# S5 output stage: full-width y matmuls, re-layout of the result through a DRAM tile, and token reordering moved to the GLU stage

A Trainium2 kernel in Tile, reviewed for correctness before it was run.

## The reference

~~~python
import math
import jax, jax.numpy as jnp
from jax import lax
import numpy as np
D_MODEL = 2048
BATCH = 1
SEQ = 256
DEPTH = 1
SSM_WIDTH = D_MODEL // 2
SSM_GROUP = 16
SSM_GROUPS = SSM_WIDTH // SSM_GROUP
SSM_STATE = 64
ATTN_WIDTH = D_MODEL - SSM_WIDTH
HEAD_DIM = 128
N_HEADS = ATTN_WIDTH // HEAD_DIM
DILATED_BRANCHES = ((128, 1), (512, 4), (2048, 16))
FFN_HIDDEN = ((8 * D_MODEL + 3 * 256 - 1) // (3 * 256)) * 256
IN_PROJ_WIDTH = SSM_WIDTH + 3 * ATTN_WIDTH
N_MOD = 6
DT_MIN = 1e-3
DT_MAX = 1e-1
NORM_EPS = 1e-6
MASK_VALUE = -1e30
kernel_name = "hybrid_s5_dilated_alibi_block"
def _rms(x, w):
    xf = x.astype(jnp.float32)
    y = xf * lax.rsqrt(jnp.mean(xf * xf, axis=-1, keepdims=True) + NORM_EPS)
    return y * w.astype(jnp.float32)
def _modulate(y, shift, scale):
    return y * (1.0 + scale.astype(jnp.float32)[:, None, :]) + shift.astype(jnp.float32)[:, None, :]
def _complex_linear_combine(e1, e2):
    a1r, a1i, b1r, b1i = e1
    a2r, a2i, b2r, b2i = e2
    ar = a1r * a2r - a1i * a2i
    ai = a1r * a2i + a1i * a2r
    br = a2r * b1r - a2i * b1i + b2r
    bi = a2r * b1i + a2i * b1r + b2i
    return ar, ai, br, bi
def _s5_mixer(u, a_re, a_im, log_dt, b_re, b_im, c_re, c_im, d, w_glu):
    B, S, _ = u.shape
    f32 = jnp.float32
    uf = u.astype(f32).reshape(B, S, SSM_GROUPS, SSM_GROUP)
    a_re = a_re.astype(f32)
    a_im = a_im.astype(f32)
    dt = jnp.exp(log_dt.astype(f32))[:, None]
    mag = jnp.exp(a_re * dt)
    abar_re = mag * jnp.cos(a_im * dt)
    abar_im = mag * jnp.sin(a_im * dt)
    num_re = abar_re - 1.0
    num_im = abar_im
    den = a_re * a_re + a_im * a_im
    z_re = (num_re * a_re + num_im * a_im) / den
    z_im = (num_im * a_re - num_re * a_im) / den
    b_re = b_re.astype(f32)
    b_im = b_im.astype(f32)
    bbar_re = z_re[..., None] * b_re - z_im[..., None] * b_im
    bbar_im = z_re[..., None] * b_im + z_im[..., None] * b_re
    bu_re = jnp.einsum('bsgc,gnc->sbgn', uf, bbar_re)
    bu_im = jnp.einsum('bsgc,gnc->sbgn', uf, bbar_im)
    a_seq_re = jnp.broadcast_to(abar_re[None, None], (S, 1, SSM_GROUPS, SSM_STATE))
    a_seq_im = jnp.broadcast_to(abar_im[None, None], (S, 1, SSM_GROUPS, SSM_STATE))
    _, _, h_re, h_im = lax.associative_scan(
        _complex_linear_combine, (a_seq_re, a_seq_im, bu_re, bu_im), axis=0)
    y = (jnp.einsum('sbgn,gcn->bsgc', h_re, c_re.astype(f32))
         - jnp.einsum('sbgn,gcn->bsgc', h_im, c_im.astype(f32))
         + d.astype(f32) * uf)
    y = jax.nn.gelu(y.reshape(B, S, SSM_WIDTH))
    return y * jax.nn.sigmoid(y @ w_glu.astype(f32))
def _dilated_branch(q, k, v, slopes, window, dilation):
    B, S, H, E = q.shape
    blk = window // dilation
    span = blk * dilation
    s_pad = ((S + span - 1) // span) * span
    pad = s_pad - S
    L = s_pad // dilation
    nb = L // blk
    def strided_blocks(t):
        t = jnp.pad(t, ((0, 0), (0, pad), (0, 0), (0, 0)))
        t = t.reshape(B, L, dilation, H, E).transpose(0, 2, 3, 1, 4)
        return t.reshape(B, dilation, H, nb, blk, E)
    qb, kb, vb = strided_blocks(q), strided_blocks(k), strided_blocks(v)
    def with_prev(t):
        prev = jnp.concatenate([jnp.zeros_like(t[:, :, :, :1]), t[:, :, :, :-1]], axis=3)
        return jnp.concatenate([prev, t], axis=4)
    kc, vc = with_prev(kb), with_prev(vb)
    scores = jnp.einsum('bdhnqe,bdhnke->bdhnqk', qb, kc)
    qi = jnp.arange(blk)[:, None]
    ki = jnp.arange(2 * blk)[None, :]
    dist = qi + blk - ki
    band = (dist >= 0) & (dist <= blk)
    first = (jnp.arange(nb) == 0)[:, None, None]
    valid = band[None] & ~(first & (ki < blk)[None])
    bias = -slopes[:, None, None, None] * (dilation * dist).astype(jnp.float32)[None, None]
    scores = jnp.where(valid, scores + bias, MASK_VALUE)
    m = jnp.max(scores, axis=-1)
    p = jnp.exp(scores - m[..., None])
    l = jnp.sum(p, axis=-1)
    o = jnp.einsum('bdhnqk,bdhnke->bdhnqe', p, vc)
    m = m.reshape(B, dilation, H, L).transpose(0, 3, 1, 2).reshape(B, s_pad, H)[:, :S]
    l = l.reshape(B, dilation, H, L).transpose(0, 3, 1, 2).reshape(B, s_pad, H)[:, :S]
    o = o.reshape(B, dilation, H, L, E).transpose(0, 3, 1, 2, 4).reshape(B, s_pad, H, E)[:, :S]
    return m, l, o
def _dilated_attention(q, k, v, q_norm_w, k_norm_w):
    B, S, _ = q.shape
    q = _rms(q.reshape(B, S, N_HEADS, HEAD_DIM), q_norm_w) * (HEAD_DIM ** -0.5)
    k = _rms(k.reshape(B, S, N_HEADS, HEAD_DIM), k_norm_w)
    v = v.astype(jnp.float32).reshape(B, S, N_HEADS, HEAD_DIM)
    slopes = jnp.exp2(-8.0 * jnp.arange(1, N_HEADS + 1, dtype=jnp.float32) / N_HEADS)
    outs = [_dilated_branch(q, k, v, slopes, w, dl) for (w, dl) in DILATED_BRANCHES]
    ms = jnp.stack([o[0] for o in outs])
    ls = jnp.stack([o[1] for o in outs])
    os_ = jnp.stack([o[2] for o in outs])
    w = jnp.exp(ms - jnp.max(ms, axis=0, keepdims=True))
    num = jnp.sum(w[..., None] * os_, axis=0)
    den = jnp.sum(w * ls, axis=0)
    return (num / den[..., None]).reshape(B, S, ATTN_WIDTH)
def setup_inputs(seed: int = 0) -> dict:
    key = jax.random.key(seed)
    ks = jax.random.split(key, 24)
    f32 = jnp.float32
    nrm = lambda k, shape, s: jax.random.normal(k, shape, f32) * s
    D, G, N, C = D_MODEL, SSM_GROUPS, SSM_STATE, SSM_GROUP
    x = jax.random.normal(ks[0], (BATCH, SEQ, D), f32)
    c = jax.random.normal(ks[1], (BATCH, D), f32)
    w_ada = nrm(ks[2], (DEPTH, D, N_MOD * D), 0.5 * D ** -0.5)
    b_ada = nrm(ks[3], (DEPTH, N_MOD * D), 0.05)
    norm1_w = 1.0 + nrm(ks[4], (DEPTH, D), 0.02)
    w_in = nrm(ks[5], (DEPTH, D, IN_PROJ_WIDTH), D ** -0.5)
    ssm_a_re = -0.5 + nrm(ks[6], (DEPTH, G, N), 0.01)
    ssm_a_im = jnp.pi * jnp.arange(N, dtype=f32)[None, None, :] + nrm(ks[7], (DEPTH, G, N), 0.01)
    ssm_log_dt = jax.random.uniform(ks[8], (DEPTH, G), f32, math.log(DT_MIN), math.log(DT_MAX))
    ssm_b_re = nrm(ks[9], (DEPTH, G, N, C), (2 * C) ** -0.5)
    ssm_b_im = nrm(ks[10], (DEPTH, G, N, C), (2 * C) ** -0.5)
    ssm_c_re = nrm(ks[11], (DEPTH, G, C, N), (2 * N) ** -0.5)
    ssm_c_im = nrm(ks[12], (DEPTH, G, C, N), (2 * N) ** -0.5)
    ssm_d = nrm(ks[13], (DEPTH, G, C), 1.0)
    ssm_w_glu = nrm(ks[14], (DEPTH, SSM_WIDTH, SSM_WIDTH), SSM_WIDTH ** -0.5)
    q_norm_w = 1.0 + nrm(ks[15], (DEPTH, HEAD_DIM), 0.02)
    k_norm_w = 1.0 + nrm(ks[16], (DEPTH, HEAD_DIM), 0.02)
    w_out = nrm(ks[17], (DEPTH, D, D), D ** -0.5)
    norm2_w = 1.0 + nrm(ks[18], (DEPTH, D), 0.02)
    w_ffn_gate = nrm(ks[19], (DEPTH, D, FFN_HIDDEN), D ** -0.5)
    w_ffn_up = nrm(ks[20], (DEPTH, D, FFN_HIDDEN), D ** -0.5)
    w_ffn_down = nrm(ks[21], (DEPTH, FFN_HIDDEN, D), FFN_HIDDEN ** -0.5)
    return {"x": x, "c": c, "w_ada": w_ada, "b_ada": b_ada, "norm1_w": norm1_w,
            "w_in": w_in, "ssm_a_re": ssm_a_re, "ssm_a_im": ssm_a_im,
            "ssm_log_dt": ssm_log_dt, "ssm_b_re": ssm_b_re, "ssm_b_im": ssm_b_im,
            "ssm_c_re": ssm_c_re, "ssm_c_im": ssm_c_im, "ssm_d": ssm_d,
            "ssm_w_glu": ssm_w_glu, "q_norm_w": q_norm_w, "k_norm_w": k_norm_w,
            "w_out": w_out, "norm2_w": norm2_w, "w_ffn_gate": w_ffn_gate,
            "w_ffn_up": w_ffn_up, "w_ffn_down": w_ffn_down}
def reference(x, c, w_ada, b_ada, norm1_w, w_in, ssm_a_re, ssm_a_im, ssm_log_dt,
              ssm_b_re, ssm_b_im, ssm_c_re, ssm_c_im, ssm_d, ssm_w_glu,
              q_norm_w, k_norm_w, w_out, norm2_w, w_ffn_gate, w_ffn_up, w_ffn_down):
    cond = jax.nn.silu(c)
    splits = [SSM_WIDTH, SSM_WIDTH + ATTN_WIDTH, SSM_WIDTH + 2 * ATTN_WIDTH]
    for i in range(DEPTH):
        mod = cond @ w_ada[i] + b_ada[i]
        shift1, scale1, gate1, shift2, scale2, gate2 = jnp.split(mod, N_MOD, axis=-1)
        h = _modulate(_rms(x, norm1_w[i]), shift1, scale1).astype(x.dtype)
        proj = h @ w_in[i]
        u, q, k, v = jnp.split(proj, splits, axis=-1)
        y_ssm = _s5_mixer(u, ssm_a_re[i], ssm_a_im[i], ssm_log_dt[i], ssm_b_re[i], ssm_b_im[i],
                          ssm_c_re[i], ssm_c_im[i], ssm_d[i], ssm_w_glu[i])
        y_att = _dilated_attention(q, k, v, q_norm_w[i], k_norm_w[i])
        mixed = jnp.concatenate([y_ssm, y_att], axis=-1).astype(x.dtype) @ w_out[i]
        x = x + gate1[:, None, :] * mixed
        h2 = _modulate(_rms(x, norm2_w[i]), shift2, scale2).astype(x.dtype)
        ffn = (jax.nn.silu(h2 @ w_ffn_gate[i]) * (h2 @ w_ffn_up[i])) @ w_ffn_down[i]
        x = x + gate2[:, None, :] * ffn
    return x
_drawn_inputs = setup_inputs
def setup_inputs(seed=0):
    import zlib
    import numpy as np
    out = dict(_drawn_inputs(seed))
    spreads = {}
    factors = {'norm1_w': 8.0,
     'ssm_a_re': 64.0,
     'ssm_a_im': 64.0,
     'ssm_log_dt': 64.0,
     'ssm_b_re': 64.0,
     'ssm_b_im': 64.0,
     'ssm_c_re': 64.0,
     'ssm_c_im': 64.0,
     'q_norm_w': 8.0,
     'k_norm_w': 8.0,
     'norm2_w': 8.0}
    for name, (base, spread) in spreads.items():
        noise = np.random.default_rng([zlib.crc32(name.encode()), seed]).standard_normal(out[name].shape)
        drawn = base * np.exp(spread * noise) if base else spread * noise
        out[name] = __import__('jax').numpy.asarray(drawn.astype(out[name].dtype))
    for name, factor in factors.items():
        out[name] = (out[name] * factor).astype(out[name].dtype)
    return out
~~~

## The kernel before

This version passed the check below.

Parts that the change does not touch are left out, as marked.

~~~python
import math
from contextlib import ExitStack
import concourse.bass as bass
import concourse.tile as tile
from concourse import mybir
F32 = mybir.dt.float32
F32R = mybir.dt.float32r
I32 = mybir.dt.int32
AF = mybir.ActivationFunctionType
ALU = mybir.AluOpType
AX = mybir.AxisListType
PSUM = bass.MemoryType.PSUM
D = 2048
HID = 5632
NB_F = HID // 512
EPS = 1e-6
LA = 1
LM = 2
NHL = 3
RAW = 6
HP = 60
NTAB = 6
NT = 3
TB = 1.2
SB = 2.2
UC = (1, 0, 1)
TPC = (0, 1)
BO = (0, 2, 4, 6, 1, 3, 5, 7)
TI = 2
TH = 1
HP2 = 1
U0 = 9
LORD = (3, 0, 1, 2)
HH = 100
NPT = 2
NEX = 1.6
NEX2 = 0.9
NDB = 7
DV = ((4, 12, 4),)
DV0 = 80
DVS = 6
GPE = ()
QN_ACT = True
NS1 = 30
NBC = 10
RATE = 1.45
LEAD = 2
COLS = {}
_w = 0
for _n, _k in (("c", 16), ("w1", 16), ("w2", 16), ("bsh1", 16), ("bsc1", 16), ("bsh2", 16), ("bsc2", 16),
               ("wq", 1), ("wk", 1), ("are", 32), ("aim", 32), ("ldt", 32), ("d", 32), ("id", 128)):
    COLS[_n] = (_w, _w + _k)
    _w += _k
NSM = _w
def body(tc, sm, tabs, bc, brow, x, wada, wg2, win, wglu, wout, wgate, wup, wdown, out):
    nc = tc.nc
    V, A, PE, G, SP = nc.vector, nc.scalar, nc.tensor, nc.gpsimd, nc.sync
    es = ExitStack()
    pool = lambda name, bufs=1, **k: es.enter_context(tc.tile_pool(name=name, bufs=bufs, **k))
    const = pool("const")
    ring = pool("ring")
    act = pool("act")
    xp = pool("xp")
    acc_p = pool("accp", space=PSUM)
    ms_p = pool("msp", space=PSUM)
    def acc(shape, name="acc"):
        return acc_p.tile(shape, F32, name=name, tag="acc", bufs=2)
    def ms(shape, name="ms"):
        return ms_p.tile(shape, F32, name=name, tag="ms", bufs=3)
    smt = const.tile([128, NSM], F32, name="smt")
    A.dma_start(smt, sm)
    xt = [xp.tile([128, D], F32, name=f"x{t}", tag="x", bufs=2) for t in range(2)]
    for t in range(2):
        A.dma_start(xt[t], x[t])
    col = lambda n: smt[:, COLS[n][0]:COLS[n][1]]
    ident = col("id")
    ones = const.tile([128, 128], F32, name="ones")
    V.memset(ones, 1.0)
    def rsqrt(pool_, v, n, tag):
        y = pool_.tile([128, n], F32, name="rsy" + tag)
        t = pool_.tile([128, n], F32, name="rst" + tag)
        V.tensor_scalar(out=y.bitcast(I32), in0=v.bitcast(I32), scalar1=1, scalar2=None, op0=ALU.arith_shift_right)
        V.tensor_scalar(out=y.bitcast(I32), in0=y.bitcast(I32), scalar1=-1, scalar2=0x5F3759DF, op0=ALU.mult, op1=ALU.add)
        for _ in range(3):
            V.tensor_tensor(out=t, in0=y, in1=y, op=ALU.mult)
            V.tensor_tensor(out=t, in0=t, in1=v, op=ALU.mult)
            V.tensor_scalar(out=t, in0=t, scalar1=-0.5, scalar2=1.5, op0=ALU.mult, op1=ALU.add)
            V.tensor_tensor(out=y, in0=y, in1=t, op=ALU.mult)
        return y
    es.enter_context(tc.manual_schedule(engines={mybir.EngineType.SP}))
    def load(src):
        raw = ring.tile([128, 2, 512], F32, name="raw", bufs=RAW)
        SP.dma_start(raw.rearrange("p k n -> p (k n)"), src)
        return raw
# ... lines 95 to 104 left out
    def ahead(n, place=None):
        while len(ready) < n and order:
            raw = load(order.pop())
            if place:
                hl = place([128, 2, 2, 512], "whl", F32R)
                hi, lo = hl[:, 0], hl[:, 1]
            else:
                hi = ring.tile([128, 2, 512], F32R, name="whi", bufs=NHL)
                lo = ring.tile([128, 2, 512], F32R, name="wlo", bufs=NHL)
            with tc.high_priority(offset=HP):
                A.copy(hi, raw)
            with tc.high_priority(offset=HP2):
                V.tensor_tensor(out=lo, in0=raw, in1=hi.bitcast(F32), op=ALU.subtract)
            ready.append((hi, lo))
    def take():
        ahead(LA)
        return ready.pop(0)
    def split(dst, src):
        A.copy(dst[:, :, 0], src)
        V.tensor_tensor(out=dst[:, :, 1], in0=src, in1=dst[:, :, 0].bitcast(F32), op=ALU.subtract)
    def mm_tok(ps, lhs, hl, j, first, last, ts_=range(2)):
        hi, lo = hl
        for t in ts_:
            for n, (a, w) in enumerate(((0, hi), (0, lo), (1, hi))):
                PE.matmul(ps[t] if type(ps) is list else ps[:, t], lhsT=lhs(a, t), rhs=w[:, j], start=first and n == 0, stop=last and n == 2)
    s1 = ExitStack()
    sp1 = lambda name, bufs=1, **k: s1.enter_context(tc.tile_pool(name=name, bufs=bufs, **k))
    p1 = sp1("p1")
    p2 = sp1("p2")
    P8 = lambda shape, name, dt=F32: p2.tile(shape, dt, name=name, tag="s8", bufs=7)
    T4 = lambda shape, name: p2.tile(shape, F32, name=name, tag="t4", bufs=2)
    T2 = lambda shape, name: p2.tile(shape, F32, name=name, tag="t2", bufs=2)
    def WK(name):
        w = p2.tile([128, 3, 512], F32, name=name, tag="wk", bufs=2)
        def part(i, *shape):
            n = math.prod(shape)
            names = "abcd"[:len(shape)]
            v = w[:, i, 0:n]
            return v.rearrange(f"p ({' '.join(names)}) -> p {' '.join(names)}", **dict(zip(names, shape)))
        return part
    cs = const.tile([128, 16], F32, name="cs")
    c7 = p1.tile([128, 16, 7], F32, name="c7")
    V.memset(c7, 0.0)
    with tc.high_priority(offset=HH):
        A.activation(cs, col("c"), AF.Tanh, scale=0.5)
        V.tensor_scalar(out=cs, in0=cs, scalar1=0.5, scalar2=0.5, op0=ALU.mult, op1=ALU.add)
        V.tensor_tensor(out=cs, in0=cs, in1=col("c"), op=ALU.mult)
        V.tensor_copy(c7[:, :, 3], cs)
    ada_ps = ms_p.tile([128, 512], F32, name="ada", bufs=1)
    V.memset(ada_ps, 0.0)
    sel = p1.tile([128, 4], F32, name="sel")
    V.reduce_sum(sel, ident.rearrange("p (q r) -> p r q", q=4)[:, 0:4], axis=AX.X)
    gcol = {n: const.tile([128, 16], F32, name=n) for n in ("g1", "sh1", "g2", "sh2")}
    gate1 = {}
    done_b = set()
    MOD = {0: ("sh1", "bsh1", None), 1: ("g1", "bsc1", "w1"), 3: ("sh2", "bsh2", None), 4: ("g2", "bsc2", "w2")}
    h_hook = []
    def EXTRA(si, n):
        if n == 0 and si < 7:
            return act, "act", 4
        if n == 1:
            return (act, "act", 4) if si < 3 else (xp, "x", 2)
    def ada_finish(parts, ev, whole=False):
        kind, g0, ng = parts[0]
        n = len(parts)
        pc = ms([128, ng, n], "adac")
        for j in range(ng):
            PE.matmul(pc[:, j], lhsT=ev[:, j * 128:(j + 1) * 128], rhs=ones[:, 0:1] if whole else sel[:, 0:n], start=True, stop=True)
        for i, (kind, g0, _) in enumerate(parts):
            cols = slice(g0, g0 + ng)
# ... lines 175 to 181 left out
    def ada_stream(sets):
        pend = None
        for si, parts in enumerate(sets):
# ... lines 185 to 194 left out
            for n, (i, h) in enumerate(steps):
# ... lines 196 to 198 left out
                for t in range(nb):
# ... lines 200 to 204 left out
                    if t == 2:
                        pr_ = home[0].tile([128, 2, 1024], F32, name="rawp", tag=home[1], bufs=home[2])
                    SP.dma_start(pr_[:, t - 2], src)
                    wts.append(pr_[:, t - 2])
                for t in reversed(range(nb)):
                    for j in range(nk):
                        kc = (h + t) * nk + j
                        q = kc % 4
                        PE.matmul(ps[32 * q:32 * q + 4, 0:w], lhsT=c7[:, kc, 3 - i:7 - i], rhs=wts[t][:, j * w:(j + 1) * w],
                                  start=q not in seen, stop=n == len(steps) - 1 and (nk == 2 or t == 0))
                        seen.add(q)
# ... lines 216 to 223 left out
            with tc.high_priority(offset=HH):
                A.copy(ev[:, 0:w], ps[:, 0:w])
            pend = (parts, ev)
            yield
# ... lines 228 to 238 left out
        for b in range(4):
            gb = g[:, b * 512:(b + 1) * 512]
            ps = ada_ps
            for h in range(8):
                wt = load(wada[8 + b, h])
                for j in range(2):
                    if b in GPE:
                        kc = 2 * h + j
                        q = kc % 4
                        PE.matmul(ps[32 * q:32 * q + 4], lhsT=c7[:, kc, 3:7], rhs=wt[:, j], start=kc < 4, stop=kc >= 12)
                        continue
                    V.scalar_tensor_tensor(out=gb, in0=wt[:, j], scalar=cs[:, 2 * h + j:2 * h + j + 1], in1=gb, op0=ALU.mult, op1=ALU.add)
# ... lines 251 to 254 left out
            pb = ms([128, 512], "adab")
            PE.matmul(pb, lhsT=ones, rhs=gb, start=True, stop=True)
            A.copy(gb, pb)
    def ada_dve():
        for kind, g0, ng in DV:
            gv = p1.tile([128, 512], F32, name="gv", tag="gv", bufs=1)
# ... lines 261 to 269 left out
            yield
            ada_finish([(kind, g0, ng)], gv, True)
    ada = ada_stream([[(0, 2 * p, 2), (1, 2 * p, 2)] for p in range(8)]
                     + [[v for v in [(k, 4 * b, 4) for b in range(4)] if v not in DV] for k in (3, 4)])
# ... lines 274 to 283 left out
    rsx = p2.tile([128, 256], F32, name="rsx", tag="hd", bufs=1)
    def x_norm():
        ss1 = p1.tile([128, 2], F32, name="ss1")
        for h in range(2):
            xn = P8([128, 8, 256], f"xT{h}")
            for t in range(2):
                for i in range(2):
                    for k in range(4):
                        kc = h * 8 + i * 4 + k
                        PE.transpose(uacc[i][:, k, t * 128:(t + 1) * 128], xt[t][:, kc * 128:(kc + 1) * 128], ident)
                if h == 0:
                    junk = P8([128, D], "junk")
                    A.activation(junk, xt[t], AF.Square, accum_out=ss1[:, t:t + 1])
                    yield
            for i in range(2):
                (V.tensor_copy if i else A.copy)(xn[:, 4 * i:4 * i + 4], uacc[i])
            xnT.append(xn)
            yield
            if h == 0:
                with tc.high_priority(offset=HH):
# ... lines 304 to 306 left out
                    for t in range(2):
                        dg = T2([128, 128], "dgx")
                        V.tensor_scalar(out=dg, in0=ident, scalar1=rs1[:, t:t + 1], scalar2=None, op0=ALU.mult)
                        PE.matmul(rb[:, t * 128:t * 128 + 128], lhsT=ones, rhs=dg, start=True, stop=True)
                    A.copy(rsx, rb)
                yield
    def SC(n, w=32):
        return p1.tile([128, w], F32, name="ss_" + n)
# ... lines 315 to 322 left out
    pw = p1.tile([128, 5, 3, 32], F32, name="pw")
    rho4 = SC("rho4")
    el = p1.tile([128, 6, 2, 32], F32, name="el")
    bct = P8([128, 4, 32, 16], "bct")
    def s5_consts():
        MAGIC = 12582912.0
        stt = lambda o, a_, sc, b_, o0, o1: V.scalar_tensor_tensor(out=o, in0=a_, scalar=sc, in1=b_, op0=o0, op1=o1)
        def horner(o, x, cs_):
            ts(o, x, cs_[-1], None, ALU.mult)
# ... lines 332 to 335 left out
        ki = p1.tile([128, 32], I32, name="ki")
        def vexp(o, x, kf, r):
            ts(r, x, -87.3, 88.7, ALU.max, ALU.min)
            ts(kf, r, 1.0 / math.log(2.0), MAGIC, ALU.mult, ALU.add)
            ts(kf, kf, MAGIC, None, ALU.subtract)
            for cst in (0.693359375, math.log(2.0) - 0.693359375):
                stt(r, kf, -cst, r, ALU.mult, ALU.add)
# ... lines 343 to 358 left out
        ts(tmpb, th, 1.0 / (2 * math.pi), MAGIC, ALU.mult, ALU.add)
        ts(tmpb, tmpb, MAGIC, None, ALU.subtract)
        for cst in (C1, C2, C3):
            stt(th, tmpb, -cst, th, ALU.mult, ALU.add)
# ... lines 363 to 426 left out
    HV = ((slice(0, 64), slice(0, 16)), (slice(64, 128), slice(16, 32)))
    wv_t, te_p, rot_done = {}, {}, set()
    def te_parts(m):
        te = te_p[m // 2]
        T = te[:, 512 * (m % 2):512 * (m % 2) + 512].rearrange("p (q r c) -> p q r c", q=4, r=4)
        E = te[:, 1024:2048].rearrange("p (e q j) -> p e q j", e=2, q=8)
        return T, E[:, :, 4 * (m % 2):4 * (m % 2) + 4]
    def ssm_rot(mp):
        if mp == 2:
            te = xp.tile([128, D], F32, name="te", tag="x", bufs=2)
        else:
            te = p2.tile([128, D], F32, name="te", tag="te", bufs=2)
        te_p[mp] = te
        E = te[:, 1024:2048].rearrange("p (e q j) -> p e q j", e=2, q=8)
        pr = slice(8 * mp, 8 * mp + 8)
        wk = WK("wkr")
        G.memset(E[:, 0, :, 0:1], 1.0)
        G.memset(E[:, 1, :, 0:1], 0.0)
        ea, eb = wk(0, 2, 8, 32), wk(1, 2, 8, 32)
        for l in range(6):
            n = 1 << l
            for dst, r in ((ea, 0), (eb, 1)):
                f = el[:, l, r, pr].unsqueeze(1).unsqueeze(3).to_broadcast([128, 2, 8, n])
                tt(dst[:, :, :, 0:n], E[:, :, :, 0:n], f, ALU.mult)
            tt(E[:, 0, :, n:2 * n], ea[:, 0, :, 0:n], eb[:, 1, :, 0:n], ALU.subtract)
            tt(E[:, 1, :, n:2 * n], ea[:, 1, :, 0:n], eb[:, 0, :, 0:n], ALU.add)
            if l == 3:
# ... lines 454 to 458 left out
    def ssm_tables(m):
# ... lines 460 to 466 left out
        wst = T4([128, 4, 2, 4, 32], "wst")
        wk = WK("wkt")
        T, _ = te_parts(m)
        Tf = T.rearrange("p q r c -> p (q r c)")
        c0 = Tf[:, 0:256].rearrange("p (q e c) -> p q e c", q=4, e=2)
        kT = Tf[:, 256:384]
        G.memset(c0, 0.0)
        Vt = wv[:, 1]
        G.memset(wst, 0.0)
        G.memset(Vt, 0.0)
        ta, tb = wk(0, 2, 4, 3, 16), wk(1, 2, 4, 3, 16)
        dn = wk(2, 4, 2, 4, 16)
        for e in range(2):
            Bb = Bm[:, e].unsqueeze(2).to_broadcast([128, 4, 3, 16])
            for dst, r in ((ta, 0), (tb, 1)):
                pb = pw[:, 1:4, r, pr].rearrange("p k q -> p q k").unsqueeze(3).to_broadcast([128, 4, 3, 16])
                tt(dst[:, e], pb, Bb, ALU.mult)
        tt(dn[:, :, 0, 0:3], ta[:, 0, :, ::-1], tb[:, 1, :, ::-1], ALU.subtract)
        tt(dn[:, :, 1, 0:3], ta[:, 1, :, ::-1], tb[:, 0, :, ::-1], ALU.add)
        for e in range(2):
            A.copy(dn[:, :, e, 3], Bm[:, e])
        for ps_, cs_ in HV:
            A.copy(wst[ps_, :, :, :, cs_].rearrange("p q e i c -> p (q e i) c"), dn[ps_].rearrange("p q e i c -> p (q e i) c"))
            for e in range(2):
                A.copy(c0[ps_, :, e, cs_], Cm[ps_, e])
        yield 1.6
        va, vb = wk(0, 2, 4, 4, 16), wk(1, 2, 4, 4, 16)
        for e in range(2):
            Cb = Cm[:, e].unsqueeze(2).to_broadcast([128, 4, 4, 16])
            for dst, r in ((va, 0), (vb, 2)):
                pb = pw[:, 1:5, r, pr].rearrange("p k q -> p q k").unsqueeze(3).to_broadcast([128, 4, 4, 16])
                tt(dst[:, e], pb, Cb, ALU.mult)
        yield 1.4
        for h in range(2):
            ps = ms([128, 4, 128], "wtp")
            for q2 in range(2):
                for e in range(2):
                    PE.transpose(ps[:, q2 * 2 + e], wst[:, h * 2 + q2, e].rearrange("p i c -> p (i c)"), ident)
            A.copy(wv[:, 0, 2 * h:2 * h + 2].rearrange("p q e i c -> p (q e) (i c)"), ps)
        pk = ms([128, 128], "pk")
        for e in range(2):
            for Q in range(4):
                PE.matmul(pk[32 * Q:32 * Q + 32], lhsT=c0[:, Q, e], rhs=wst[:, Q, e].rearrange("p i c -> p (i c)"), start=e == 0,
                          stop=e == 1, tile_position=(0, 32 * Q))
        A.copy(kT, pk)
        pk2 = ms([128, 128], "pk2")
        PE.transpose(pk2, kT, ident)
        A.copy(T[:, :, 3], pk2.rearrange("p (q c) -> p q c", q=4))
        G.memset(T[:, :, 0:3], 0.0)
        tt(dn[:, :, 0], va[:, 0], vb[:, 1], ALU.subtract)
        tt(dn[:, :, 1], va[:, 1], vb[:, 0], ALU.add)
        for ps_, cs_ in HV:
            A.copy(Vt[ps_, :, :, :, cs_].rearrange("p q e i c -> p (q e i) c"), dn[ps_].rearrange("p q e i c -> p (q e i) c"))
        yield 0.7
        for Q in range(4):
            V.scalar_tensor_tensor(out=T[96:128, Q, 3], in0=ident[96:128, 96:128], scalar=col("d")[96:128, 4 * m + Q:4 * m + Q + 1],
                                   in1=T[96:128, Q, 3], op0=ALU.mult, op1=ALU.add)
        for i in range(3):
            A.copy(T[32 * i:32 * i + 32, :, 2], T[32 * i + 32:32 * i + 64, :, 3])
        A.copy(T[0:64, :, 1], T[64:128, :, 3])
        A.copy(T[0:32, :, 0], T[96:128, :, 3])
        yield 0.5
    uacc = [acc([128, 4, 256], f"uacc{i}") for i in range(2)]
# ... lines 530 to 535 left out
    def make_h_(p):
        if p % 2 == 0:
            hT.append(act.tile([128, 4, 2, 256], F32R, name="hT", tag="act", bufs=4))
        tmp = T2([128, 2, 256], "htmp")
        for k in range(2):
# ... lines 541 to 545 left out
            A.activation(h[:, 0], tmp[:, k], AF.Identity, bias=sh)
            V.scalar_tensor_tensor(out=h[:, 1], in0=tmp[:, k], scalar=sh, in1=h[:, 0].bitcast(F32), op0=ALU.add, op1=ALU.subtract)
        units.append(u_units(p, hT[-1][:, p % 2 * 2:p % 2 * 2 + 2]))
    h_hook.append(make_h)
    def u_units(p, h):
        for b in range(2):
            hl = take()
            for j in range(2):
                kc = p * 2 + j
                for c in range(4):
                    w = slice(c * 128, c * 128 + 128)
                    for n, (wt, a) in enumerate(((hl[0], 0), (hl[0], 1), (hl[1], 0))):
                        PE.matmul(uacc[b][:, c], lhsT=wt[:, j, w], rhs=h[:, j, a], start=(kc == 0 and n == 0 and c % 2 == 0),
                                  stop=(kc == 15 and n == 2), skip_group_check=True)
                    if c % 2:
                        yield
# ... lines 562 to 564 left out
        for j in range(2):
            kc = p * 2 + j
            mm_tok(q0, lambda a, t: h[:, j, a, t * 128:(t + 1) * 128], hl, j, kc == 0, kc == 15)
            yield
    def unit():
# ... lines 570 to 592 left out
    U_ = []
    def u_copy(b):
        if not U_:
            U_.append(xp.tile([128, 8, 4, 64], F32, name="U", tag="x", bufs=2))
        U = U_[0]
        for Q in range(4):
            for i in range(4):
                src = uacc[b][32 * Q:32 * Q + 32].rearrange("p m (j i) -> p m i j", i=4)[:, :, i]
                (A.copy if UC[(Q * 4 + i) % 3] else V.tensor_copy)(U[32 * i:32 * i + 32, 4 * b:4 * b + 4, Q], src)
    debt = [0.0]
    def tab_step(budget):
# ... lines 604 to 623 left out
    while units:
# ... lines 625 to 627 left out
        unit()
    yT = [P8([128, 4, 2, 256], f"yT{i}", F32R) for i in range(2)]
    U = U_[0]
    def ssm_batch(m):
        while m // 2 not in rot_done:
            yield None
        wv = wv_t[m]
        Vt = wv[:, 1]
        T, E = te_parts(m)
        S = ms([128, 2, 4, 64], "S")
        for Q in range(4):
            for e in range(2):
                PE.matmul(S[:, e, Q], lhsT=wv[:, 0, Q, e].rearrange("p i c -> p (i c)"), rhs=U[:, m, Q], start=True, stop=True)
        wk = WK("wks")
        a, b, s = (wk(i, 2, 4, 64) for i in range(3))
        A.copy(s, S)
        yield 0.0
        Er = E[:, 0].unsqueeze(1).to_broadcast([128, 2, 4, 64])
        Ei = E[:, 1].unsqueeze(1).to_broadcast([128, 2, 4, 64])
        tt(a, s, Er, ALU.mult)
        tt(b, s, Ei, ALU.mult)
        tt(s[:, 0], a[:, 0], b[:, 1], ALU.add)
        tt(s[:, 1], a[:, 1], b[:, 0], ALU.subtract)
        yield 2.0
        g, a2, b2 = a, b, s
        for e in range(2):
            for Q in range(4):
                V.tensor_tensor_scan(out=g[:, e, Q], data0=rho4[:, 4 * m + Q:4 * m + Q + 1].to_broadcast([128, 64]), data1=s[:, e, Q],
                                     initial=0.0, op0=ALU.mult, op1=ALU.add)
        yield 1.1
        tt(a2, g, Er, ALU.mult)
        tt(b2, g, Ei, ALU.mult)
        hp = g
        V.memset(hp[:, :, :, 0:1], 0.0)
        tt(hp[:, 0, :, 1:64], a2[:, 0, :, 0:63], b2[:, 1, :, 0:63], ALU.subtract)
        tt(hp[:, 1, :, 1:64], a2[:, 1, :, 0:63], b2[:, 0, :, 0:63], ALU.add)
        yield 2.0
        yield None
        y = ms([128, 4, 64], "y")
        for Q in range(4):
            yq = y[32 * Q:32 * Q + 32]
            for r in range(4):
                PE.matmul(yq[:, r], lhsT=T[:, Q, r], rhs=U[:, m, Q], start=r == 0, stop=False, skip_group_check=True,
                          tile_position=(0, 32 * Q))
            for r in range(4):
                for e in range(2):
                    PE.matmul(yq[:, r], lhsT=Vt[:, Q, e, r], rhs=hp[:, e, Q], start=False, stop=e == 1, skip_group_check=True,
                              tile_position=(0, 32 * Q))
        ysb, t1 = wk(1, 64, 4), wk(2, 64, 4)
        A.copy(ysb, y.rearrange("p r j -> p j r"))
        A.activation(t1, ysb, AF.Square)
        yield 0.0
        ts(t1, t1, 0.044715, 1.0, ALU.mult, ALU.add)
        tt(t1, t1, ysb, ALU.mult)
        A.activation(t1, t1, AF.Tanh, scale=math.sqrt(2.0 / math.pi))
        yield 0.6
        V.scalar_tensor_tensor(out=ysb, in0=t1, scalar=1.0, in1=ysb, op0=ALU.add, op1=ALU.mult)
        dst = yT[m // 4][:, m % 4]
        yf = ysb.rearrange("p j r -> p (j r)")
        A.mul(dst[:, 0], yf, 0.5)
        V.scalar_tensor_tensor(out=dst[:, 1], in0=yf, scalar=0.5, in1=dst[:, 0].bitcast(F32), op0=ALU.mult, op1=ALU.subtract)
        done_b.add(m)
        yield 0.7
    dct = p1.tile([128, 2, 384], F32, name="dct")
    G.dma_start(dct.rearrange("p a n -> p (a n)"), tabs)
    wqs = p1.tile([128, 1], F32, name="wqs")
    ts(wqs, col("wq"), 128.0 ** -0.5, None, ALU.mult)
    vt = xp.tile([128, 2, 2, 512], F32, name="vt", tag="x", bufs=2)
    qkT, mixA = {}, {}
    def qk_post(b, which, ps):
        psv = [(ps[t] if type(ps) is list else ps[:, t]).rearrange("p (h e) -> p h e", h=4) for t in range(2)]
        ssq = p2.tile([128, 8], F32, name="ssq", bufs=2)
        for k in range(8):
            junk = T2([128, 128], "qsq")
            A.activation(junk, psv[k // 4][:, k % 4], AF.Square, accum_out=ssq[:, k:k + 1])
        yield 0.0
        ts(ssq, ssq, 1.0 / 128, EPS, ALU.mult, ALU.add)
        r = rsqrt(p2, ssq, 8, "q")
        yield 2.3
        qn = T4([128, 8, 128], "qn")
        if QN_ACT:
            for k in range(8):
                A.mul(qn[:, k], psv[k // 4][:, k % 4], r[:, k:k + 1])
            yield 0.0
        else:
            for t in range(2):
                tt(qn[:, 4 * t:4 * t + 4], psv[t], r[:, 4 * t:4 * t + 4].unsqueeze(2).to_broadcast([128, 4, 128]), ALU.mult)
            yield 1.2
        if which == 0:
            qkT[b] = P8([128, 2, 4, 256], "qkT")
        for hh in range(2):
            tp = ms([128, 2, 256], "qtp")
            for h2 in range(2):
                for t in range(2):
                    PE.transpose(tp[:, h2, t * 128:(t + 1) * 128], qn[:, t * 4 + hh * 2 + h2], ident)
            A.activation(qkT[b][:, which, 2 * hh:2 * hh + 2], tp, AF.Copy, scale=(wqs if which == 0 else col("wk"))[:, 0:1])
        yield 0.0
    vdone = []
    def v_post(b, ps):
        while not done_b.issuperset(range(6)):
            yield None
        A.copy(vt[:, b], ps)
        vdone.append(b)
        yield 0.0
    def head(b, h):
# ... lines 733 to 735 left out
        S = ms([128, 384], "sc")
        PE.matmul(S[:, 0:128], lhsT=q[:, 0:128], rhs=k[:, 0:128], start=True, stop=True)
        PE.matmul(S[:, 128:384], lhsT=q[:, 128:256], rhs=k, start=True, stop=True)
        yield 0.0
        if b == 1 and h % 2:
            wk = WK("wkh")
            sb, e = wk(0, 384), wk(1, 384)
        else:
            hd = p2.tile([128, 2, 384], F32, name="hd", bufs=1)
            sb, e = hd[:, 0], hd[:, 1]
        V.scalar_tensor_tensor(out=sb, in0=dct[:, 0], scalar=2.0 ** -(4 * b + h + 1), in1=S, op0=ALU.mult, op1=ALU.add)
        st = p2.tile([128, 4], F32, name="ast", bufs=3)
# ... lines 748 to 759 left out
        for t in range(2):
            A.mul(e[:, parts[t]], sb[:, parts[t]], st[:, 2 + t:3 + t])
        yield 0.8
        tp = ms([128, 384], "ptp")
        PE.transpose(tp[:, 0:128], e[:, 0:128], ident)
        PE.transpose(tp[:, 128:256], e[:, 128:256], ident)
        PE.transpose(tp[:, 256:384], e[:, 256:384], ident)
        pT = sb
        A.copy(pT, tp)
        yield 0.0
        while b not in vdone:
            yield None
        o = ms([128, 256], "ao")
        hs = slice(h * 128, h * 128 + 128)
        PE.matmul(o, lhsT=vt[:, b, 0, hs], rhs=pT[:, 0:256], start=True, stop=False)
        PE.matmul(o[:, 128:256], lhsT=vt[:, b, 1, hs], rhs=pT[:, 256:384], start=False, stop=True)
        yield 0.0
        A.copy(mixA[b][:, h, 0], o)
        V.tensor_tensor(out=mixA[b][:, h, 1], in0=o, in1=mixA[b][:, h, 0].bitcast(F32), op=ALU.subtract)
        yield 0.4
    lanes = [[], [], [], []]
# ... lines 781 to 793 left out
    def step(budget=SB):
        nstep[0] += 1
        debt[0] = max(debt[0] - budget, -budget)
        pace = lambda n: int(min(n, NS1) * NEX + max(n - NS1, 0) * NEX2)
        for _ in range(pace(nstep[0]) - pace(nstep[0] - 1)):
            debt[0] += ada_next()
# ... lines 800 to 816 left out
    for b in range(2):
        for which, blk in ((0, 2 + b), (1, 4 + b), (2, 6 + b)):
            if blk == 2:
                lanes[3].append(qk_post(b, which, q0))
                continue
            ps = acc([128, 2, 512], "qkv")
            for hf in range(8):
                hl = take()
                for j in range(2):
                    kc = hf * 2 + j
                    mm_tok(ps, lambda a, t: hT[kc // 4][:, kc % 4, a, t * 128:(t + 1) * 128], hl, j, kc == 0, kc == 15)
                step()
            if which < 2:
                lanes[3].append(qk_post(b, which, ps))
            else:
                lanes[3].append(v_post(b, ps))
                for h in range(4):
                    lanes[2 + h % 2 * b].append(head(b, h))
    mix = []
    flush([0, 1])
    for nb in range(2):
        z = acc([128, 4, 256], "z")
        for hf in range(4):
            hl = take()
            for j in range(2):
                kc = hf * 2 + j
                for c in range(4):
                    w = slice(c * 128, c * 128 + 128)
                    for n, (wt, a) in enumerate(((hl[0], 0), (hl[0], 1), (hl[1], 0))):
                        PE.matmul(z[:, c], lhsT=wt[:, j, w], rhs=yT[kc // 4][:, kc % 4, a], start=(kc == 0 and n == 0 and c % 2 == 0),
                                  stop=(kc == 7 and n == 2), skip_group_check=True)
            step()
        th_ = T4([128, 4, 256], "zth")
        A.activation(th_, z, AF.Tanh, scale=0.5)
        yy = T4([128, 4, 256], "zy")
        tt(yy, yT[nb][:, :, 0].bitcast(F32), yT[nb][:, :, 1].bitcast(F32), ALU.add)
        V.scalar_tensor_tensor(out=yy, in0=th_, scalar=1.0, in1=yy, op0=ALU.add, op1=ALU.mult)
        mt = act.tile([128, 4, 2, 256], F32R, name="mixS", tag="act", bufs=4)
        A.mul(mt[:, :, 0], yy, 0.5)
        V.scalar_tensor_tensor(out=mt[:, :, 1], in0=yy, scalar=0.5, in1=mt[:, :, 0].bitcast(F32), op0=ALU.mult, op1=ALU.subtract)
        mix.append(mt)
    x1 = [xp.tile([128, D], F32, name=f"x1{t}", tag="x", bufs=2) for t in range(2)]
    ss2 = const.tile([128, 2, 4], F32, name="ss2")
    def wout_part(ps, nb, hfs):
        for hf in hfs:
            hl = take()
            for j in range(2):
                kc = hf * 2 + j
                src = mix[kc // 4]
                mm_tok(ps, lambda a, t: src[:, kc % 4, a, t * 128:(t + 1) * 128], hl, j, kc == 0, kc == 15)
            step()
    def wout_post(ps, nb, t):
        ns = slice(nb * 512, nb * 512 + 512)
        tmp = T2([128, 512], "xg")
        tt(tmp, ps[t] if type(ps) is list else ps[:, t], gate1["t"][:, ns], ALU.mult)
        tt(x1[t][:, ns], tmp, x1[t][:, ns], ALU.add)
        j2 = T2([128, 512], "xsq")
        A.activation(j2, x1[t][:, ns], AF.Square, accum_out=ss2[:, t, nb:nb + 1])
    x1T = []
    def x1_turn(nb, ts_=range(2)):
        if nb % 2 == 0 and ts_[0] == 0:
            x1T.append(P8([128, 8, 256], "x1T"))
        for k2 in range(2):
            n = len(ts_) * 128
            tp = ms([128, 2, n], "xtp")
            for k in range(2):
                c0 = nb * 512 + (k2 * 2 + k) * 128
                for i, t in enumerate(ts_):
                    PE.transpose(tp[:, k, i * 128:(i + 1) * 128], x1[t][:, c0:c0 + 128], ident)
            kl = (nb % 2) * 4 + k2 * 2
            A.copy(x1T[nb // 2][:, kl:kl + 2, ts_[0] * 128:ts_[0] * 128 + n], tp)
    ps0 = acc([128, 2, 512], "wo")
    wout_part(ps0, 0, range(0, 4))
# ... lines 890 to 913 left out
    v2 = const.tile([128, 2], F32, name="v2")
# ... lines 915 to 919 left out
    h2T = [act.tile([128, 4, 2, 256], F32R, name="h2T", tag="act", bufs=4) for _ in range(4)]
    rsb = [ms([128, 128], "rsb0"), ada_ps[:, 0:128]]
    def norm2(t):
        v, y, u = (const.tile([128, 1], F32, name=f"n2{n}{t}") for n in "vyu")
# ... lines 924 to 936 left out
        dg = p2.tile([128, 128], F32, name="dg", tag="hd", bufs=1)
        ts(dg, ident, y, 1.0 / f, ALU.mult, ALU.mult)
        PE.matmul(rsb[t], lhsT=ones, rhs=dg, start=True, stop=True)
    def h2_prep(kc, ts_):
        c = slice(ts_[0] * 128, ts_[-1] * 128 + 128)
# ... lines 942 to 947 left out
        V.scalar_tensor_tensor(out=h[:, 1], in0=f, scalar=gcol["sh2"][:, kc:kc + 1], in1=h[:, 0].bitcast(F32), op0=ALU.add,
                               op1=ALU.subtract)
        yield
    def preps(t):
# ... lines 952 to 957 left out
    def last_mm(t):
        for i, hl in enumerate(hls):
            for j in range(2):
                kc = (8 - NT + i) * 2 + j
                mm_tok(ps, lambda a, t: mix[kc // 4][:, kc % 4, a, t * 128:(t + 1) * 128], hl, j, False, kc == 15, [t])
    last_mm(0)
    wout_post(ps, 3, 0)
# ... lines 965 to 979 left out
    rsw = p2.tile([128, 256], F32, name="rsw", tag="hd", bufs=1)
    for t in range(2):
        A.copy(rsw[:, t * 128:t * 128 + 128], rsb[t])
    for kc in range(2 * LEAD, 16):
        for _ in h2_prep(kc, [0, 1]):
# ... lines 985 to 987 left out
    f1 = s2.enter_context(tc.tile_pool(name="f1", bufs=1, reuse_waits="tile"))
    aT = []
    gate2 = f1.tile([128, D], F32, name="gate2")
# ... lines 991 to 1000 left out
    def g2fin():
        for j in range(4):
            pb = ms([128, 512], "g2b")
            PE.matmul(pb, lhsT=ones, rhs=gate2[:, j * 512:(j + 1) * 512], start=True, stop=True)
            A.copy(gate2[:, j * 512:(j + 1) * 512], pb)
    turn_q = []
    def turn_a():
        while turn_q:
            nb, sg = turn_q.pop()
            if nb < NB_F - 1:
                at = f1.tile([128, 4, 2, 256], F32R, name="aT", tag="aT", bufs=NB_F - 1)
            else:
                at = act.tile([128, 4, 2, 256], F32R, name="aT", tag="act", bufs=4)
            for k2 in range(2):
                tp = ms([128, 2, 256], "atp")
                for k in range(2):
                    for t in range(2):
                        PE.transpose(tp[:, k, t * 128:(t + 1) * 128], sg[:, t, (k2 * 2 + k) * 128:(k2 * 2 + k + 1) * 128], ident)
                split(at[:, 2 * k2:2 * k2 + 2], tp)
            aT.append(at)
    for nb in range(NB_F):
        pss = []
        for wsrc in (wgate, wup):
# ... lines 1024 to 1026 left out
            for t in range(2):
                for i, hl in enumerate(hls):
                    for j in range(2):
                        kc = i * 2 + j
                        mm_tok(ps, lambda a, t: h2T[kc // 4][:, kc % 4, a, t * 128:(t + 1) * 128], hl, j, kc == 0, False, [t])
            for hf in range(lead, 8):
                hl = take()
                for j in range(2):
                    kc = hf * 2 + j
                    mm_tok(ps, lambda a, t: h2T[kc // 4][:, kc % 4, a, t * 128:(t + 1) * 128], hl, j, kc == 0, kc == 15)
                if hf == TH:
                    turn_a()
# ... lines 1039 to 1041 left out
            if len(pss) == 1:
                sg = f1.tile([128, 2, 512], F32, name="sg", tag="sg", bufs=2)
# ... lines 1044 to 1048 left out
    NL = 2
    def dn_mm(ps, hls, hf0, ts_):
        for i, hl in enumerate(hls):
            for j in range(2):
                kc = (hf0 + i) * 2 + j
                mm_tok(ps, lambda a, t: aT[kc // 4][:, kc % 4, a, t * 128:(t + 1) * 128], hl, j, kc == 0, kc == 43, ts_)
    def dn_post(ps, nb, t, np_):
        o = f1.tile([128, 512], F32, name="o", tag="sg", bufs=2)
# ... lines 1057 to 1078 left out
def layout(inputs):
    import numpy as np
    f = lambda n: np.ascontiguousarray(inputs[n]).astype(np.float32, copy=False)
    ca = np.ascontiguousarray
    def tiles(w):
        K, N = w.shape
        return ca(w.reshape(K // 256, 2, 128, N // 512, 512).transpose(3, 0, 2, 1, 4).reshape(N // 512, K // 256, 128, 1024))
    colv = lambda v: v.reshape(-1, 128).T
    wada, bada = f("w_ada")[0], f("b_ada")[0].reshape(6, D)
    pairs = lambda a: a.reshape(32, 2, 64).transpose(1, 2, 0).reshape(128, 32)
    parts = {"c": colv(f("c")[0]), "w1": colv(f("norm1_w")[0]), "w2": colv(f("norm2_w")[0]),
# ... lines 1090 to 1093 left out
             "d": np.tile(f("ssm_d")[0].reshape(32, 32).T, (4, 1)),
# ... lines 1095 to 1113 left out
def program(arrays):
    import concourse.bacc as bacc
    nc = bacc.Bacc("TRN2", target_bir_lowering=False, num_devices=1)
    aps = {k: nc.dram_tensor(k, v.shape, F32, kind="ExternalInput").ap() for k, v in arrays.items()}
    out = nc.dram_tensor("out", (2, 128, D), F32, kind="ExternalOutput").ap()
# ... lines 1119 to 1128 left out
~~~

## The change

The change replaces the 32-column, per-residue y matmuls of each S5 batch with 128-column ones, so each group quarter Q needs three matmuls instead of twelve. The result then lies as (r c) on partitions and (Q, j) along the free axis. It passes through GELU and the hi/lo split in that layout, goes out to a DRAM tile, and returns as 32-partition blocks in channel order. The columns of yT stay in (r, j) order through the GLU matmul, and the return to natural token order happens where th_ and yy are formed.

~~~diff
--- before.py
+++ after.py
@@ -60,8 +60,9 @@
     const = pool("const")
     ring = pool("ring")
     act = pool("act")
     xp = pool("xp")
+    dram = pool("dram", space=bass.MemoryType.DRAM)
     acc_p = pool("accp", space=PSUM)
     ms_p = pool("msp", space=PSUM)
     def acc(shape, name="acc"):
         return acc_p.tile(shape, F32, name=name, tag="acc", bufs=2)
@@ -140,8 +141,9 @@
             n = math.prod(shape)
             names = "abcd"[:len(shape)]
             v = w[:, i, 0:n]
             return v.rearrange(f"p ({' '.join(names)}) -> p {' '.join(names)}", **dict(zip(names, shape)))
+        part.w = w
         return part
     cs = const.tile([128, 16], F32, name="cs")
     c7 = p1.tile([128, 16, 7], F32, name="c7")
     V.memset(c7, 0.0)
@@ -664,29 +666,29 @@
         yield 2.0
         yield None
         y = ms([128, 4, 64], "y")
         for Q in range(4):
-            yq = y[32 * Q:32 * Q + 32]
-            for r in range(4):
-                PE.matmul(yq[:, r], lhsT=T[:, Q, r], rhs=U[:, m, Q], start=r == 0, stop=False, skip_group_check=True,
-                          tile_position=(0, 32 * Q))
-            for r in range(4):
-                for e in range(2):
-                    PE.matmul(yq[:, r], lhsT=Vt[:, Q, e, r], rhs=hp[:, e, Q], start=False, stop=e == 1, skip_group_check=True,
-                              tile_position=(0, 32 * Q))
-        ysb, t1 = wk(1, 64, 4), wk(2, 64, 4)
-        A.copy(ysb, y.rearrange("p r j -> p j r"))
+            PE.matmul(y[:, Q], lhsT=T[:, Q].rearrange("p r c -> p (r c)"), rhs=U[:, m, Q], start=Q == 0, stop=False, skip_group_check=True)
+            for e in range(2):
+                PE.matmul(y[:, Q], lhsT=Vt[:, Q, e].rearrange("p r c -> p (r c)"), rhs=hp[:, e, Q], start=False, stop=e == 1,
+                          skip_group_check=True)
+        ysb, t1 = wk(2, 4, 64), wk(1, 4, 64)
+        A.copy(ysb, y)
         A.activation(t1, ysb, AF.Square)
         yield 0.0
         ts(t1, t1, 0.044715, 1.0, ALU.mult, ALU.add)
         tt(t1, t1, ysb, ALU.mult)
         A.activation(t1, t1, AF.Tanh, scale=math.sqrt(2.0 / math.pi))
         yield 0.6
         V.scalar_tensor_tensor(out=ysb, in0=t1, scalar=1.0, in1=ysb, op0=ALU.add, op1=ALU.mult)
-        dst = yT[m // 4][:, m % 4]
-        yf = ysb.rearrange("p j r -> p (j r)")
-        A.mul(dst[:, 0], yf, 0.5)
-        V.scalar_tensor_tensor(out=dst[:, 1], in0=yf, scalar=0.5, in1=dst[:, 0].bitcast(F32), op0=ALU.mult, op1=ALU.subtract)
+        hi, lo = wk(0, 4, 64), wk(1, 4, 64)
+        A.mul(hi.bitcast(F32R), ysb, 0.5)
+        V.scalar_tensor_tensor(out=lo.bitcast(F32R), in0=ysb, scalar=0.5, in1=hi, op0=ALU.mult, op1=ALU.subtract)
+        yd = dram.tile([4, 32, 2, 4, 64], F32R, name="yd", tag="yd", bufs=4)
+        G.dma_start(yd.rearrange("r c a q j -> (r c) a (q j)"), wk.w[:, 0:2, 0:256].bitcast(F32R))
+        dst = yT[m // 4][:, m % 4].rearrange("p a (r j) -> p a r j", r=4)
+        for Q in range(4):
+            G.dma_start(dst[32 * Q:32 * Q + 32], yd[:, :, :, Q].rearrange("r c a j -> c a r j"))
         done_b.add(m)
         yield 0.7
     dct = p1.tile([128, 2, 384], F32, name="dct")
     G.dma_start(dct.rearrange("p a n -> p (a n)"), tabs)
@@ -846,11 +848,15 @@
                         PE.matmul(z[:, c], lhsT=wt[:, j, w], rhs=yT[kc // 4][:, kc % 4, a], start=(kc == 0 and n == 0 and c % 2 == 0),
                                   stop=(kc == 7 and n == 2), skip_group_check=True)
             step()
         th_ = T4([128, 4, 256], "zth")
-        A.activation(th_, z, AF.Tanh, scale=0.5)
+        nat = lambda v: v.rearrange("p m (r j) -> p m j r", r=4)
+        tq = lambda v: v.rearrange("p m (j r) -> p m j r", r=4)
+        for c in range(4):
+            A.activation(tq(th_)[:, c], nat(z)[:, c], AF.Tanh, scale=0.5)
         yy = T4([128, 4, 256], "zy")
-        tt(yy, yT[nb][:, :, 0].bitcast(F32), yT[nb][:, :, 1].bitcast(F32), ALU.add)
+        for c in range(4):
+            tt(tq(yy)[:, c], nat(yT[nb][:, :, 0].bitcast(F32))[:, c], nat(yT[nb][:, :, 1].bitcast(F32))[:, c], ALU.add)
         V.scalar_tensor_tensor(out=yy, in0=th_, scalar=1.0, in1=yy, op0=ALU.add, op1=ALU.mult)
         mt = act.tile([128, 4, 2, 256], F32R, name="mixS", tag="act", bufs=4)
         A.mul(mt[:, :, 0], yy, 0.5)
         V.scalar_tensor_tensor(out=mt[:, :, 1], in0=yy, scalar=0.5, in1=mt[:, :, 0].bitcast(F32), op0=ALU.mult, op1=ALU.subtract)
~~~

## The check

The check is the build for the chip, then a run in the instruction-level simulator with its race detector on. The run must end, and the outputs must be finite and agree with the reference within bounds. The ways it can end:

A. it passes
B. a data race: two accesses to the same memory (SBUF, PSUM or DRAM) that nothing orders, a PSUM bank conflict among them
C. a semaphore race: a wait that different increments can meet, or an increment or clear that is not ordered with a wait and can change what the wait sees
D. deadlock or hang: instructions wait on each other for ever, whether the build finds the cycle, the simulator stops, or the run times out
E. NaN or inf turns up in an output or on the way
F. wrong values: finite, but they differ from the reference by more than the check allows
G. a read of memory that was never written or still holds another tile's data, or an access out of bounds
H. the build refuses the kernel: no space, an operand or instruction that the hardware rules do not allow, or a check of the builder such as low-precision accumulation
I. the chip stops the program with an error

## The review, before the run

**PSUM tile y.** `y[:, Q]` is 64 fp32 columns and the four Qs take 1 KiB of one bank. The first matmul has `start=Q == 0` and M=128. By the Trainium skill's PSUM page it clears the written-bits of the whole bank in all four quadrants. For Q=1..3 the T matmul finds clear bits and overwrites, and the two Vt matmuls accumulate. All twelve are on PE into one tile, so Tile keeps their order. The z stage already uses this idiom with `c % 2 == 0`. Safe.

**Operand shapes.** `T` is a view "p q r c" with r stride 32, so `T[:, Q]` merges to 128 contiguous columns. `Vt[:, Q, e]` has the same inner shape as `wv[:, 0, Q, e]`, which the S matmul already flattens. Output partition is 32r+c, where it used to be partition 32Q+c, column block r. The sums are the same.

**Work tile aliasing.** `hp` is wk(0), and a2 and b2 are wk(1) and wk(2).
- `ysb` takes wk(2) and `t1` takes wk(1); both are written after y, which depends on hp and hence on a2 and b2.
- `hi` overwrites wk(0) after the y matmuls have read hp, a WAR that Tile tracks on the tile.
- `lo` overwrites t1 only after `ysb` has consumed it.
- The DMA source `wk.w[:, 0:2, 0:256]` is exactly hi and lo, 256 elements each. No unwritten byte is read.

**DRAM tile yd.** The write view "(r c) a (q j)" has strides 512, 256, 1, matching partition 32r+c, a, Q·64+j. The read `yd[:, :, :, Q]` as "c a r j" is [32, 2, 4, 64]. `dst[32 * Q:32 * Q + 32]` has the same shape, and channel 32Q+c lands on the partition it had before. Four DMAs cover all 128 partitions. Both hops are DMAs on a Tile-managed tile, so the RAW between them gets a completion wait. Queue order alone would not suffice.

**F32R over DMA.** The skill's DMA page says a float32r destination counts as a cast and must be issued from GpSimd. Both hops use `G.dma_start`, and the values are already rounded, so the cast changes nothing.

**Token order.** U is filled with token 4j+i, so r is the residue. yT columns are r·64+j and z inherits them. `nat` views (r j) as j, r; `tq` views the destination (j r) as j, r. Thus `th_` and `yy` both hold token 4j+r, and `mt` is natural. Both yT operands of `yy` go through `nat`. No other reader of yT appears in the shown code.

**Slots and deadlock.** Yields and budgets are unchanged, so trace order is too. yT is first written at the same trace points, now by a DMA. The wk slot is now released by the DMA to yd, no longer by a write into yT, which couples tags less than before. SP is the only manually scheduled engine and gains nothing. `done_b` guards tracing of the vt copy over te's slot; te's readers are still traced before `done_b.add(m)`.

**Space.** yd is 256 KiB in DRAM, with no new SBUF or PSUM. Banks stay at 2·2 + 3 + 1 = 8.

**Numerics.** The GELU formula, hi/lo split and accumulated products are the same.

**Least trusted place.** The return DMA. Its DRAM side has four dimensions as written, [512,32], [256,2], [16384,4], [1,64], of which the first two merge. The SBUF side collapses to 32×512 and must be split to match. Every other DMA visible here has at most three dimensions as written. No page consulted gives a dimension limit, but a builder limit of three would refuse this one if it counted the dimensions as written. The count is harmless: 256 runs of 256 B. The partition is dim 0 on the SBUF side, as required.

A 0.63, B 0.05, C 0.01, D 0.05, E 0.01, F 0.05, G 0.03, H 0.16, I 0.01.

Forecast: A

## The result

The version passed the check. It also gave the right result on a Trainium2 chip.

## Which parts matter

Each of these was run through the same check:

- the change without its part at lines 668 to 677 (from `yq = y[32 * Q:32 * Q + 32]`) of the kernel before: gave wrong values ("output 0 (1, 256, 2048): relative error 6.834e-01 (under 2e-2 is asked for); farthest at (0, 133, 1596): -109.17523193359375 for 18.35609245300293")
- the change without its part at lines 685 to 688 (from `dst = yT[m // 4][:, m % 4]`) of the kernel before: gave wrong values ("output 0 (1, 256, 2048): relative error 6.274e-01 (under 2e-2 is asked for); farthest at (0, 222, 1869): 63.58064270019531 for -64.25465393066406")

## Why

**The y bank.** In each batch the twelve matmuls all run on PE into one tile. `start=Q == 0` clears the bank's written-bits once. For each Q the T product opens the 64 columns of `y[:, Q]`, and the two Vt products close them before the next Q begins.

Had no matmul carried a start, the T products would have added to what the slot's previous user left wherever its written-bits were still set. Had all four T products been issued first, each with its own start, a later start would have cleared the bits of earlier columns, and the first Vt product there would have overwritten instead of added. Both slips are reasoning, not run.

**The work tile.** `ysb` and `t1` take wk(2) and wk(1), which held b2 and a2. `hi` takes wk(0), which held hp. `lo` takes wk(1), whose last reader is the statement that folds `t1` into `ysb`.

The outgoing DMA sends `wk.w[:, 0:2, 0:256]`, which is exactly hi and lo. Leaving `ysb` in wk(1) would have made `lo` overwrite its own input in place, element for element, as the statement that folds `t1` into `ysb` already does; by itself that is no fault.

**The round trip.** After the new matmuls, partition 32r+c holds free columns (q, j). The store writes them to `yd` in that order. Each of the four loads reads `yd[:, :, :, Q]` as "c a r j" into partitions 32Q to 32Q+31, so channel 32Q+c returns to the partition that the GLU weights expect, with columns (r, j).

The loads read what the store wrote, so they must wait for its completion. No line states that wait: Tile derives it from the tile `yd`. The pass with the race detector on supports it. A `bufs` of 1 in place of 4 would not mean a wrong value; that is not run.

**The two runs with a part left out.** Keeping the old matmuls and the old copy into `ysb`, while the rest of the change stays, gave a relative error of 6.834e-01. Data already on partition 32Q+c, with columns (j, r), then goes through a swap meant for partition 32r+c with columns (q, j).

Keeping the old direct write into `yT` gave 6.274e-01. The residue r is then read as the channel block. So in this kernel neither the new matmul layout without the DRAM trip nor the trip without the new layout gave right values.

**Token order.** The columns of `rhs` pass through a matmul independently, so z keeps (r, j). `nat` reads j, r and `tq` writes j, r, so column 4j+r of `th_` and `yy` holds token 4j+r. `wout_part` slices `mix` by `t * 128:(t + 1) * 128`, so it needs that natural order.

Without this part, tokens would be permuted before `w_out`. With `nat` missing on the low operand of `yy` alone, the high part of one token would meet the low part of another, an error only about as large as the split's remainder; missing on the high operand, nearly the whole value would belong to another token. None of these was run.

**What is not settled.** The two left-out runs test layout, not ordering: no variant removed a wait or reduced a slot count. The GLU part was never left out alone. Nothing shown says whether the new version is faster.

## On a chip

A simulator pass alone is no proof that the loads of `yd` see the landed store on silicon. The DMA page of the Trainium skill says that sharing a queue does not order two DMAs and only the full completion count does, and the pass with the race detector on supports that the loads wait for it. Here the version also gave the right result on a Trainium2 chip. Its time on the chip is shown by nothing.

## The review in hindsight

The forecast was right. The deciding step followed one element through the whole path: partition 32r+c with columns (q, j), out through `yd`, back to partition 32Q+c with columns (r, j), and then through `nat` and `tq` to token 4j+r. The two runs with a part left out confirm that the matmul layout and the DRAM trip belong together; `nat` and `tq` were not left out.

The largest doubt was a possible limit on the dimensions of the return DMA, under H at 0.16. The accepted build settles it: the view "c a r j" is allowed here. The doubt was stated as unsupported by any page and was not allowed to overturn the forecast, which was the right weight.

One place could have gone further. The review notes that both operands of `yy` go through `nat`, but does not say that missing it on the low side alone would be a small error rather than a large one, and so a slip that is hard to see in the output. That is a gap in depth, not a wrong step.

## What to carry to other kernels

When a change moves an axis between partitions and the free dimension, write down the partition and column order after every hop and check them as a chain: in the two left-out runs here, a change with one of these parts missing gave relative errors above 0.6. Check that the last consumer that depends on order, here a token slice, receives the natural order again. Where a DRAM tile carries the data between two DMAs, look for what makes the second wait for the first one's completion, because the queue does not.
